# A change to a kernel

A Trainium2 kernel in Tile for eight cores. Each change is traced through the code before it is run; then its result is given, and at the end why.

## The inputs

From the reference program:

~~~python
D_MODEL = 1024
BATCH = 1
SEQ = 256
DEPTH = 2
N_MIXERS = 2
N_HEADS = 16
HEAD_DIM = D_MODEL // N_HEADS
Q_BLOCK = 128
CONV_WIDTH = 31
D_FF = 7 * D_MODEL // 2
N_EXPERTS = 8
TOP_K = 2
EPS = 1e-6
N_EVEN = (DEPTH + 1) // 2
N_ODD = DEPTH // 2
kernel_name = "fox_conformer_moe_hybrid"
_drawn_inputs = setup_float32
def setup_float32(seed: int = 0) -> dict:
    key = jax.random.key(0)
    ks = jax.random.split(key, 32)
    D, F, E, H, W = D_MODEL, D_FF, N_EXPERTS, N_HEADS, CONV_WIDTH
    nrm = lambda k, shape, fan_in: jax.random.normal(k, shape, jnp.float32) * (fan_in ** -0.5)
    gain = lambda k, shape: 1.0 + 0.02 * jax.random.normal(k, shape, jnp.float32)
    bias = lambda k, shape: 0.02 * jax.random.normal(k, shape, jnp.float32)
    return {
        "x": jax.random.normal(ks[0], (BATCH, SEQ, D), jnp.float32),
        "attn_norm": gain(ks[1], (N_EVEN, D)),
        "w_qkv": nrm(ks[2], (N_EVEN, D, 3 * D), D),
        "w_fgate": nrm(ks[3], (N_EVEN, D, H), D),
        "b_fgate": jax.random.uniform(ks[4], (N_EVEN, H), jnp.float32, 1.0, 4.0),
        "w_attn_out": nrm(ks[5], (N_EVEN, D, D), D),
        "conv_norm": gain(ks[6], (N_ODD, D)),
        "w_pw1": nrm(ks[7], (N_ODD, D, 2 * D), D),
        "b_pw1": bias(ks[8], (N_ODD, 2 * D)),
        "w_dw": nrm(ks[9], (N_ODD, W, D), W),
        "b_dw": bias(ks[10], (N_ODD, D)),
        "conv_ln_g": gain(ks[11], (N_ODD, D)),
        "conv_ln_b": bias(ks[12], (N_ODD, D)),
        "w_pw2": nrm(ks[13], (N_ODD, D, D), D),
        "b_pw2": bias(ks[14], (N_ODD, D)),
        "dense_norm": gain(ks[15], (N_EVEN, D)),
        "w_dense_gate": nrm(ks[16], (N_EVEN, D, F), D),
        "w_dense_up": nrm(ks[17], (N_EVEN, D, F), D),
        "w_dense_down": nrm(ks[18], (N_EVEN, F, D), F),
        "moe_norm": gain(ks[19], (N_ODD, D)),
        "w_router": nrm(ks[20], (N_ODD, D, E), D),
        "w_exp_gate": nrm(ks[21], (N_ODD, E, D, F), D),
        "w_exp_up": nrm(ks[22], (N_ODD, E, D, F), D),
        "w_exp_down": nrm(ks[23], (N_ODD, E, F, D), F),
        "final_norm": gain(ks[24], (D,)),
    }
def setup_float32(seed=0):
    import zlib
    import numpy as np
    out = dict(_drawn_inputs(seed))
    spreads = {}
    factors = {'b_pw1': 3.569, 'conv_ln_b': 2.685, 'final_norm': 2.851}
    for name, (base, spread) in spreads.items():
        noise = np.random.default_rng([zlib.crc32(name.encode()), seed]).standard_normal(out[name].shape)
        drawn = base * np.exp(spread * noise) if base else spread * noise
        out[name] = __import__('jax').numpy.asarray(drawn.astype(out[name].dtype))
    for name, factor in factors.items():
        out[name] = (out[name] * factor).astype(out[name].dtype)
    return out
def setup_inputs():
    return {k: jnp.asarray(v).astype(jnp.bfloat16) for k, v in setup_float32(0).items()}
~~~

## The kernel

This version passes the check below.

~~~python
from concourse import mybir
import concourse.bass as bass
BF = mybir.dt.bfloat16
F32 = mybir.dt.float32
I32 = mybir.dt.int32
ALU = mybir.AluOpType
ACT = mybir.ActivationFunctionType
AX = mybir.AxisListType
G8 = [list(range(8))]
EPS = 1e-6
KB = 1024
def input_shard_spec():
    a8 = ("core_a", "core_b", "hbm")
    return {
        "w_attn_out": (None, None, a8),
        "w_dense_gate": (None, None, a8),
        "w_dense_up": (None, None, a8),
        "w_dense_down": (None, a8, None),
        "w_exp_gate": (None, a8, None, None),
        "w_exp_up": (None, a8, None, None),
        "w_exp_down": (None, a8, None, None),
    }
def kernel(tc, ins, outs):
    nc = tc.nc
    v, s, t, g = nc.vector, nc.scalar, nc.tensor, nc.gpsimd
    out = outs[0]
    with tc.sbuf_pool(name="sb", bufs=1) as sb, tc.psum_pool(name="ps", bufs=8) as pp:
        TB = 8 * KB
        C0 = 21 * TB
        A0 = C0 + 6 * KB + 256
        def sbt(name, shape, dt, off):
            return sb.tile(shape, dt, name=name, offset=off)
        def bank(shape, dt=F32):
            return pp.tile(shape, dt, name="bank", tag="bank")
        coff = [C0]
        def const(name, shape, dt):
            n = 1
            for q in shape[1:]:
                n *= q
            n *= 4 if dt in (F32, I32, mybir.dt.uint32) else 2
            o = coff[0]
            coff[0] += (n + 31) // 32 * 32
            assert coff[0] <= A0, (name, coff[0] - A0)
            return sbt(name, shape, dt, o)
        ex = [sbt("ex%d" % i, [128, 2080], BF, A0 + 4160 * i) for i in range(3)]
        A1 = A0 + 3 * 4160
        with tc.collective(replica_groups=G8, shared_outs=[e[:] for e in ex], sems=10) as coll:
            body(tc, ins, out, sbt, bank, const, ex, A1, coll)
def body(tc, ins, out, sbt, bank, const, ex, A1, coll):
    nc = tc.nc
    v, s, t, g = nc.vector, nc.scalar, nc.tensor, nc.gpsimd
    TB = 8 * KB
    nex = [0]
    gate = []
    def send(o, i, **kw):
        sem = coll.sems[nex[0]]
        nex[0] += 1
        return sem, coll.remote_dma_broadcast_einops(o, i, remote_sem=sem, **kw)
    def recv(token, ap):
        coll.wait_inc(*token, acquire=[ap])
    def xchg(o, i, ap, loads=None, after=(), **kw):
        token = send(o, i, **kw)
        if loads is not None:
            gate.extend(after)
            loads()
        recv(token, ap[:])
    pid = nc.partition_id()
    last = []
    def sync_dep(d, on):
        tc.add_manual_dep(
            d.ins, on.ins.name, mybir.DependencyInfo(mybir.DependencyClass.Sync, mybir.DependencyReason.DATA), reason="pace"
        )
    def order(first, then):
        tc.add_manual_dep(
            then.ins, first.ins.name, mybir.DependencyInfo(mybir.DependencyClass.NoSync, mybir.DependencyReason.SCHED_ONLY), reason="order"
        )
        return then
    def ld(o, i, dep=5):
        d = nc.sync.dma_start(out=o, in_=i)
        if last:
            order(last[-1], d)
        if len(last) >= dep:
            sync_dep(d, last[-dep])
        while gate:
            sync_dep(d, gate.pop())
        last.append(d)
        return d
    def chain(*seq):
        for a, b in zip(seq, seq[1:]):
            order(a, b)
        return seq[-1]
    LNEXP, SILU = "natural_log_exp_and_others", "silu_and_others"
    def table(name, after):
        p = s.preload_act_table_set(name)
        if after is not None:
            order(after, p)
        return p
    pt = table(LNEXP, None)
    xt = sbt("xt", [128, 2, 1024], BF, 11 * TB)
    x_ = ins["x"][0].rearrange("(b p) d -> p b d", p=128)
    wq = sbt("wq", [128, 8, 386], BF, 15 * TB)
    qkv_ = ins["w_qkv"][0].rearrange("(k p) f -> p k f", p=128)
    arow = sbt("arow", [8, 128], BF, 10 * TB + 512)
    bfB = const("bfB", [128, 2], BF)
    for b in range(2):
        nc.sync.dma_start(out=xt[:, b], in_=x_[:, b])
    nc.scalar.dma_start(out=arow[:], in_=ins["attn_norm"][0].rearrange("(k p) -> k p", p=128))
    with nc.allow_non_contiguous_dma(reason="small"):
        nc.scalar.dma_start(
            out=wq[:, :, 384:386],
            in_=ins["w_fgate"][0].rearrange("(k p) f -> p k f", p=128)[:, :, bass.ds(pid * 2, 2)],
        )
        nc.scalar.dma_start(out=bfB[:], in_=ins["b_fgate"][0, bass.ds(pid * 2, 2)].partition_broadcast(128))
    for j in range(3):
        nc.sync.dma_start(out=wq[:, :, 128 * j : 128 * j + 128], in_=qkv_[:, :, bass.ds(pid * 128 + 1024 * j, 128)])
    vrow = sbt("vrow", [56, 128], BF, 10 * TB)
    crow = sbt("crow", [34, 128], BF, 10 * TB + 256)
    wrb = const("wrb", [128, 8, 8], BF)
    names = ["dense_norm", "conv_norm", "conv_ln_g", "conv_ln_b", "moe_norm", "b_pw2", "final_norm"]
    small = []
    for i, nm in enumerate(names):
        ap = ins[nm][:] if len(ins[nm].shape) == 1 else ins[nm][0]
        small.append((vrow[8 * i : 8 * i + 8, :], ap.rearrange("(k p) -> k p", p=128)))
    small.append((crow[0:31, :], ins["w_dw"][0][:, bass.ds(pid * 128, 128)]))
    small.append((crow[31:32, :], ins["b_dw"][0:1, bass.ds(pid * 128, 128)]))
    small.append((crow[32:34, :], ins["b_pw1"][0].rearrange("(h f) -> h f", h=2)[:, bass.ds(pid * 128, 128)]))
    small.append((wrb[:], ins["w_router"][0].rearrange("(k p) e -> p k e", p=128)))
    def lds(n=2):
        for _ in range(min(n, len(small))):
            o, i = small.pop(0)
            nc.sync.dma_start(out=o, in_=i)
    wo = sbt("wo", [128, 8, 128], BF, 14 * TB)
    ld(wo[:], ins["w_attn_out"][0].rearrange("(p k) f -> p k f", p=128))
    lds()
    wgu = sbt("wgu", [128, 8, 896], BF, 16 * TB)
    for j in range(2):
        for i, nm in enumerate(("w_dense_up", "w_dense_gate")):
            ld(
                wgu[:, 4 * j : 4 * j + 4, 448 * i : 448 * i + 448],
                ins[nm][0].rearrange("(k p) f -> p k f", p=128)[:, 4 * j : 4 * j + 4],
            )
            lds(3)
    wdn = sbt("wdn", [128, 4, 1024], BF, 18 * TB)
    wdn_ = ins["w_dense_down"][0]
    def ldn(c):
        r = 128 if c < 3 else 64
        ld(wdn[0:r, c], wdn_[128 * c : 128 * c + r])
    for j in range(3):
        ldn(j)
    pw1 = sbt("pw1", [128, 8, 256], BF, 14 * TB + 2 * KB)
    pw1_ = ins["w_pw1"][0].rearrange("(k p) f -> p k f", p=128)
    pw2 = sbt("pw2", [128, 8, 1024], BF, 19 * TB)
    pw2_ = ins["w_pw2"][0].rearrange("(k p) f -> p k f", p=128)
    wg_ = ins["w_exp_gate"][0, 0].rearrange("(k p) f -> p k f", p=128)
    wu_ = ins["w_exp_up"][0, 0].rearrange("(k p) f -> p k f", p=128)
    wd_ = ins["w_exp_down"][0, 0].rearrange("(c p) f -> p c f", p=128)
    eg, eu, ed = [], [], []
    expert = []
    for q in range(7):
        for nm, lst, w_, sl_ in (("eg", eg, wg_, 2 * q), ("eu", eu, wu_, 2 * q + 1)):
            a = [None]
            lst.append(a)
            for j in range(4):
                expert.append((a, "%s%d" % (nm, q), [128, 8, 512], sl_ * TB, (slice(2 * j, 2 * j + 2), slice(0, 512)), w_[:, 2 * j : 2 * j + 2, 512 * q : 512 * q + 512]))
    for q in range(7):
        a = [None]
        ed.append(a)
        for j in range(4):
            cs_, fs = (slice(j, j + 1), slice(0, 1024)) if q < 6 else (slice(0, 4), slice(256 * j, 256 * j + 256))
            expert.append((a, "ed%d" % q, [128, 4, 1024], (14 + q) * TB, (cs_, fs), wd_[:, 4 * q + cs_.start : 4 * q + cs_.stop, fs]))
    def lde(n):
        for _ in range(min(n, len(expert))):
            a, nm, shape, off, j, src = expert.pop(0)
            if a[0] is None:
                a[0] = sbt(nm, shape, BF, off)
            ld(a[0][:, j[0], j[1]], src)
    identf = const("identf", [128, 128], F32)
    g.memset(identf[:], 0.0)
    g.affine_select(out=identf[:], in_=identf[:], compare_op=ALU.not_equal, fill=1.0, base=0,
                    pattern=[[-1, 128]], channel_multiplier=1)
    identb = const("identb", [128, 128], BF)
    v.tensor_copy(identb[:], identf[:])
    ones = const("ones", [128, 128], BF)
    v.memset(ones[:], 1.0)
    onesm = const("onesm", [128, 128], BF)
    v.memset(onesm[:], 1.0 / 1024)
    tri = const("tri", [128, 256], BF)
    g.memset(tri[:], -1.0)
    g.affine_select(out=tri[:, 0:128], in_=tri[:, 0:128], compare_op=ALU.is_ge, fill=0.0, base=0,
                    pattern=[[1, 128]], channel_multiplier=-1)
    cmask = const("cmask", [128, 128], BF)
    g.memset(cmask[:], 0.0)
    g.affine_select(out=cmask[:], in_=cmask[:], compare_op=ALU.is_ge, fill=-1e30, base=0,
                    pattern=[[-1, 128]], channel_multiplier=1)
    ust = const("ust", [128, 128], BF)
    g.memset(ust[:], 1.0)
    g.affine_select(out=ust[:], in_=ust[:], compare_op=ALU.is_gt, fill=0.0, base=0,
                    pattern=[[1, 128]], channel_multiplier=-1)
    iotai = sbt("iotai", [128, 256], I32, 10 * TB + KB)
    g.iota(iotai[:], pattern=[[1, 256]], base=0, channel_multiplier=0)
    epsc = const("epsc", [128, 1], F32)
    v.memset(epsc[:], EPS)
    iotab = const("iotab", [128, 256], BF)
    g.tensor_copy(iotab[:], iotai[:])
    avp = bank([128, 8], BF)
    t.transpose(avp[:], arow[:], identb[0:8, 0:8])
    avec = const("avec", [128, 8], F32)
    v.tensor_copy(avec[:], avp[:])
    def bc(ap, n):
        return ap.unsqueeze(2).to_broadcast([ap.shape[0], ap.shape[1], n])
    def rsq(o, i, sc=1.0, after=None):
        a = s.activation(o, i, ACT.Ln, bias=epsc[0 : o.shape[0]], scale=sc)
        if after is not None:
            order(after, a)
        return s.activation(o, o, ACT.Exp, scale=-0.5)
    def spread(col, n, dst, eng=None):
        p_ = bank([128, 128 * n])
        for b in range(n):
            t.matmul(p_[:, 128 * b : 128 * b + 128], col[:, b : b + 1].to_broadcast([128, 128]), identf[:], start=True, stop=True)
        (eng or s.copy)(dst, p_[:])
    def warm(n, after, dst=None):
        d = bank([128, 256]) if dst is None else dst
        for _ in range(n):
            after = order(after, t.matmul(d[:] if dst is None else d, identb[:], tri[:], start=True, stop=True))
    xT = sbt("xT", [128, 8, 256], BF, 11 * TB + 4 * KB)
    xg = sbt("xg", [128, 8, 256], BF, 10 * TB + 2 * KB)
    ss = const("ss", [128, 2], F32)
    junk = sbt("junk", [128, 1024], BF, 9 * TB)
    tps = []
    for b in range(2):
        order(pt, s.activation(junk[:], xt[:, b], ACT.Square, accum_out=ss[:, b : b + 1]))
        tp = bank([128, 8, 128], BF)
        for k in range(8):
            t.transpose(tp[:, k], xt[:, b, 128 * k : 128 * k + 128], identb[:])
        v.tensor_tensor(xg[:, :, 128 * b : 128 * b + 128], tp[:], bc(avec[:], 128), ALU.mult)
        tps.append(tp)
    rst = const("rst", [128, 2], F32)
    rsq(rst[:], ss[:], 1.0 / 1024)
    for b in range(2):
        s.copy(xT[:, :, 128 * b : 128 * b + 128], tps[b][:])
    S0 = 12 * TB
    qT = sbt("qT", [128, 256], BF, S0)
    kT = sbt("kT", [128, 256], BF, S0 + 512)
    vv = sbt("vv", [128, 2, 128], BF, S0 + 1536)
    oo = sbt("oo", [128, 256], BF, S0 + 2048)
    ao = sbt("ao", [128, 256], BF, S0 + 3 * KB)
    zz = const("zz", [128, 2, 2], F32)
    za = const("za", [128, 2, 2], F32)
    zl = const("zl", [128, 2, 2], F32)
    lf = const("lf", [128, 2, 2], F32)
    lhi = const("lhi", [128, 2, 2], BF)
    llo = const("llo", [128, 2, 2], BF)
    zb = bank([128, 2, 2])
    for b in range(2):
        for k in range(8):
            t.matmul(zb[:, b], xg[:, k, 128 * b : 128 * b + 128], wq[:, k, 384:386], start=(k == 0), stop=(k == 7))
    for b in range(2):
        v.scalar_tensor_tensor(zz[:, b], zb[:, b], rst[:, b : b + 1], bfB[:], ALU.mult, ALU.add)
    s.activation(za[:], zz[:], ACT.Abs)
    s.activation(zl[:], za[:], ACT.Exp, scale=-1.0)
    s.activation(zl[:], zl[:], ACT.Ln, bias=1.0)
    rstA = sbt("rstA", [128, 256], F32, 9 * TB + 2 * KB)
    spread(rst, 2, rstA[:])
    v.scalar_tensor_tensor(lf[:], zz[:], 0.0, zl[:], ALU.min, ALU.subtract)
    v.tensor_copy(lhi[:], lf[:])
    v.tensor_tensor(llo[:], lf[:], lhi[:], ALU.subtract)
    qk = []
    for j in range(2):
        q = bank([128, 256])
        for k in range(8):
            t.matmul(q[:], wq[:, k, 128 * j : 128 * j + 128], xg[:, k], start=(k == 0), stop=(k == 7))
        qk.append(q)
        if j == 0:
            v.scalar_tensor_tensor(qT[:], q[:], 0.125, rstA[:], ALU.mult, ALU.mult)
        else:
            v.tensor_tensor(kT[:], q[:], rstA[:], ALU.mult)
    cells = [(h, b) for h in range(2) for b in range(2)]
    scs, pbs, sms, pfs = {}, {}, {}, {}
    for h, b in cells:
        hs = slice(64 * h, 64 * h + 64)
        w = 128 * (b + 1)
        sc = bank([128, 256])
        cols = [l[:, 0, h : h + 1].to_broadcast([128, 128]) for l in (lhi, llo)]
        t.matmul(sc[:, 0:w], cols[0], tri[:, 0:w], start=True, stop=False)
        t.matmul(sc[:, w - 128 : w], identb[:], cmask[:], start=False, stop=False, skip_group_check=True)
        if b == 1:
            for l in (lhi, llo):
                t.matmul(sc[:, 128:256], l[:, 1, h : h + 1].to_broadcast([128, 128]), tri[:, 0:128], start=False, stop=False, skip_group_check=True)
        t.matmul(sc[:, 0:w], cols[1], tri[:, 0:w], start=False, stop=False)
        t.matmul(sc[:, 0:w], qT[hs, 128 * b : 128 * b + 128], kT[hs, 0:w], start=False, stop=True)
        scs[h, b] = sc
        o = 13 * TB + 1536 + 1568 * (2 * h + b)
        pfs[h, b] = sbt("pf%d%d" % (h, b), [128, 256], F32, o)
        pbs[h, b] = sbt("pb%d%d" % (h, b), [128, 256], BF, o + 1024)
        sms[h, b] = sbt("sm%d%d" % (h, b), [128, 4], F32, o + 1536)
    for h, b in cells:
        w = 128 * (b + 1)
        sm = sms[h, b]
        v.tensor_reduce(sm[:, 0:1], scs[h, b][:, 0:w], AX.X, ALU.max, negate=True)
        s.activation(pfs[h, b][:, 0:w], scs[h, b][:, 0:w], ACT.Exp, bias=sm[:, 0:1], accum_out=sm[:, 1:2])
    vb = []
    for b in range(2):
        q = bank([128, 128])
        for k in range(8):
            t.matmul(q[:], xg[:, k, 128 * b : 128 * b + 128], wq[:, k, 256:384], start=(k == 0), stop=(k == 7))
        vb.append(q)
    for h, b in cells:
        w = 128 * (b + 1)
        sm = sms[h, b]
        v.reciprocal(sm[:, 2:3], sm[:, 1:2])
        v.tensor_scalar(pbs[h, b][:, 0:w], pfs[h, b][:, 0:w], sm[:, 2:3], None, ALU.mult)
    for b in range(2):
        s.activation(vv[:, b], vb[b][:], ACT.Copy, scale=rst[:, b : b + 1])
    for h in range(2):
        hs = slice(64 * h, 64 * h + 64)
        pts = sbt("pts%d" % h, [128, 3, 128], BF, 13 * TB + 768 * h)
        ptp = bank([128, 3, 128], BF)
        for b in range(2):
            for kb in range(b + 1):
                t.transpose(ptp[:, b + kb], pbs[h, b][:, 128 * kb : 128 * kb + 128], identb[:])
        v.tensor_copy(pts[:], ptp[:])
        po = bank([128, 256])
        t.matmul(po[:, 0:128], vv[:, 0], pts[:, 0], start=True, stop=True)
        t.matmul(po[:, 128:256], vv[:, 0], pts[:, 1], start=True, stop=False)
        lastmm = t.matmul(po[:, 128:256], vv[:, 1], pts[:, 2], start=False, stop=True)
        cpo = s.copy(oo[hs, :], po[hs, :])
    vecp = bank([128, 56], BF)
    t.transpose(vecp[:], vrow[:], identb[0:56, 0:56])
    vec = const("vec", [128, 7, 8], F32)
    v.tensor_copy(vec[:], vecp[:].rearrange("p (a k) -> p a k", k=8))
    V = {nm: vec[:, i] for i, nm in enumerate(names)}
    ccp = bank([128, 34], BF)
    t.transpose(ccp[:], crow[:], identb[0:34, 0:34])
    ccol = const("ccol", [128, 34], F32)
    v.tensor_copy(ccol[:], ccp[:])
    v.tensor_scalar(ccol[:, 0:31], ccol[:, 0:31], 0.5, None, ALU.mult)
    hb = const("hb", [128, 1], F32)
    v.tensor_scalar(hb[:], ccol[:, 33:34], 0.5, None, ALU.mult)
    def e3(i, f):
        return ex[i][:, 0 : 8 * f].rearrange("p (r f) -> p r f", f=f)
    oT = e3(0, 256)
    def l1():
        ldn(3)
        lde(2)
    warm(18, lastmm)
    xchg(oT, oo[:], ex[0], l1, (cpo,), repeat="R (q k) f -> S (R q) k f", sizes=dict(k=8))
    for k in range(8):
        v.tensor_scalar(wgu[:, k], wgu[:, k], V["dense_norm"][:, k : k + 1], None, ALU.mult)
    ap_ = bank([128, 256])
    for k in range(8):
        lastmm = t.matmul(ap_[:], wo[:, k], oT[:, k], start=(k == 0), stop=(k == 7))
    warm(24, lastmm)
    cpa = v.tensor_copy(ao[:], ap_[:])
    aT = e3(1, 256)
    def l2():
        for j in range(2):
            ld(pw1[:, :, 128 * j : 128 * j + 128], pw1_[:, :, bass.ds(pid * 128 + 1024 * j, 128)])
        for j in range(8):
            ld(pw2[:, j : j + 1], pw2_[:, j : j + 1])
        lde(7)
    xchg(aT, ao[:], ex[1], l2, (cpa,), repeat="R p f -> S p R f")
    x1 = sbt("x1", [128, 8, 256], BF, 9 * TB)
    sq = sbt("sq", [128, 8, 256], BF, 9 * TB + 4 * KB)
    for j in range(4):
        js = slice(2 * j, 2 * j + 2)
        v.tensor_tensor(x1[:, js], xT[:, js], aT[:, js], ALU.add)
        s.activation(sq[:, js], x1[:, js], ACT.Square)
    x1o = sbt("x1o", [128, 8, 32], F32, A1)
    g.tensor_tensor(x1o[:], xT[:, :, bass.ds(pid * 32, 32)], aT[:, :, bass.ds(pid * 32, 32)], ALU.add)
    wr = const("wr", [128, 8, 8], F32)
    g.tensor_tensor(wr[:], wrb[:], bc(V["moe_norm"], 8), ALU.mult)
    NV = 6
    dg = sbt("dg", [128, 31, 128], BF, 15 * TB)
    u = sbt("u", [128, 288], BF, 12 * TB + 4 * KB)
    g.memset(u[:, 0:32], 0.0)
    t_last = [None]
    def colsum(sqt, n, w, dst=None):
        p_ = bank([128, w]) if dst is None else dst
        for k in range(n):
            t_last[0] = t.matmul(p_[:] if dst is None else dst, onesm[:], sqt[:, k], start=(k == 0), stop=(k == n - 1))
        return p_
    rst1 = sbt("rst1", [128, 256], F32, 8 * TB + 6 * KB)
    act = sbt("act", [128, 4, 256], BF, 8 * TB + 4 * KB)
    def gu(i):
        p_ = bank([128, 256])
        for k in range(8):
            t.matmul(p_[:], wgu[:, k, 128 * i : 128 * i + 128], x1[:, k], start=(k == 0), stop=(k == 7))
        return p_
    r1c = const("r1c", [128, 2], F32)
    g.memset(act[64:128, 3], 0.0)
    g.memset(wdn[64:128, 3], 0.0)
    gs = sbt("gs", [128, 4, 256], F32, 8 * TB)
    lo, hi = slice(0, 64), slice(64, 128)
    def gshift(p_, c):
        if c > 0:
            v.tensor_tensor(gs[hi, c - 1], p_[lo], rst1[lo], ALU.mult)
        v.tensor_tensor(gs[lo, c], p_[hi], rst1[hi], ALU.mult)
    mix = gu(3)
    cs = bank([128, 2])
    for b in range(2):
        for k in range(8):
            t.matmul(cs[:, b : b + 1], sq[:, k, 128 * b : 128 * b + 128], onesm[:, 0:1], start=(k == 0), stop=(k == 7))
    pt = table(SILU, rsq(r1c[:], cs[:]))
    gp = gu(4)
    spread(r1c, 2, rst1[:], v.tensor_copy)
    gshift(mix, 0)
    gshift(gp, 1)
    for c in range(3):
        up = gu(c)
        asil = order(pt, s.activation(gs[:, c], gs[:, c], ACT.Silu))
        v.tensor_tensor(act[:, c], up[:], gs[:, c], ALU.mult)
        if c < 2:
            gshift(gu(5 + c), 2 + c)
        if c == 1:
            asil = order(pt, s.activation(gs[lo, 3], gs[lo, 3], ACT.Silu))
            v.tensor_tensor(act[lo, 3], mix[lo], gs[lo, 3], ALU.mult)
        for j in (range(NV, NV + 6), (), range(NV + 6, 31))[c]:
            order(asil, s.activation(dg[:, j], identb[:], ACT.Copy, scale=ccol[:, j : j + 1]))
    y = sbt("y", [128, 8, 8, 32], BF, 10 * TB + 2 * KB)
    for m in range(8):
        p_ = bank([128, 256])
        for c in range(4):
            f = (0, 1, 3, 2)[c]
            lastmm = t.matmul(p_[:], wdn[:, f, 128 * m : 128 * m + 128], act[:, f], start=(c == 0), stop=(c == 3))
        cpy = v.tensor_tensor(y[:, :, m, :], p_[:].rearrange("p (s t) -> p s t", t=32), rst1[:].rearrange("p (s t) -> p s t", t=32), ALU.mult)
    rc = e3(2, 256)
    xchg(rc, y[:].rearrange("p s m t -> p s (m t)"), ex[2], lambda: lde(6), (cpy,), rearrange="R P S F -> S P R F")
    pt = table(LNEXP, asil)
    gb = [bank([128, 2, 256]) for _ in range(4)]
    W = gb[3][:, 0]
    warm(22, lastmm, W)
    D = 18 * TB
    xs = bank([128, 256])
    for r in range(8):
        lastmm = t.matmul(xs[:], identb[:], rc[:, r], start=(r == 0), stop=(r == 7))
    warm(5, lastmm, W)
    x2 = sbt("x2", [128, 8, 32], F32, D)
    v.tensor_tensor(x2[:], xs[:].rearrange("p (k t) -> p k t", t=32), x1o[:], ALU.add)
    sq2 = sbt("sq2", [128, 8, 32], BF, D + KB)
    order(pt, s.activation(sq2[:], x2[:], ACT.Square))
    cs2 = colsum(sq2, 8, 32)
    warm(26, t_last[0], W)
    x2g = sbt("x2g", [128, 8, 32], F32, D + 2 * KB)
    v.tensor_tensor(x2g[:], x2[:], bc(V["conv_norm"], 32), ALU.mult)
    rst2 = const("rst2", [128, 32], F32)
    pt = table(SILU, rsq(rst2[:], cs2[:]))
    h2 = sbt("h2", [128, 8, 32], BF, D + KB + 512)
    cph = v.tensor_tensor(h2[:], x2g[:], rst2[:].unsqueeze(1).to_broadcast([128, 8, 32]), ALU.mult)
    hT = e3(0, 256)
    xchg(hT, h2[:].rearrange("p k t -> p (k t)"), ex[0], lambda: lde(10), (cph,), repeat="R p f -> S p R f")
    x3b = sbt("x3b", [128, 8, 32], F32, D + 2 * KB)
    ms = order(cph, v.tensor_tensor(x3b[:], x2[:], bc(V["b_pw2"], 32), ALU.add))
    for p_ in (gb[0][:], gb[1][:], gb[2][:], gb[3][:, 1]):
        ms = order(ms, v.memset(p_, 0.0))
    hk = hT.rearrange("p r (k t) -> p k r t", t=32)
    pab = []
    for half in (1, 0):
        p_ = bank([128, 256])
        for k in range(8):
            lastmm = t.matmul(p_[:].rearrange("p (r t) -> p r t", t=32), pw1[:, k, 128 * half : 128 * half + 128], hk[:, k], start=(k == 0), stop=(k == 7))
        pab.append(p_)
    warm(4, lastmm, W)
    th = sbt("th", [128, 256], F32, D + 3 * KB)
    order(pt, s.activation(th[:], pab[0][:], ACT.Tanh, scale=0.5, bias=hb[:]))
    th1 = sbt("th1", [128, 256], F32, D + 4 * KB)
    ath = s.activation(th1[:], th[:], ACT.Identity, bias=1.0)
    v.scalar_tensor_tensor(u[:, 32:288], pab[1][:], ccol[:, 32:33], th1[:], ALU.add, ALU.mult)
    pt = table(LNEXP, ath)
    cv = bank([128, 256])
    for j in range(NV, 31):
        if j == 28:
            early = lastmm
        lastmm = t.matmul(cv[:], dg[:, j], u[:, j + 2 : j + 258], start=(j == NV), stop=(j == 30))
    warm(12, lastmm, W)
    cacc = sbt("cacc", [128, 256], F32, D + 3 * KB)
    for j in range(NV):
        if j == 0:
            v.tensor_scalar(cacc[:], u[:, j + 2 : j + 258], ccol[:, j : j + 1], ccol[:, 31:32], ALU.mult, ALU.add)
        else:
            v.scalar_tensor_tensor(cacc[:], u[:, j + 2 : j + 258], ccol[:, j : j + 1], cacc[:], ALU.mult, ALU.add)
    cb_ = sbt("cb_", [128, 256], BF, D + 5 * KB)
    cpc = v.tensor_tensor(cb_[:], cv[:], cacc[:], ALU.add)
    cR = e3(1, 32)
    xchg(cR, cb_[:].rearrange("p (s t) -> p s t", t=32), ex[1], lambda: lde(13), (early,), rearrange="R P S F -> S P R F")
    xq = sbt("xq", [128, 8, 32], BF, D + KB)
    v.tensor_tensor(xq[:], cR, cR, ALU.mult)
    mp = bank([128, 2, 32])
    colsum(cR, 8, 32, mp[:, 0])
    colsum(xq, 8, 32, mp[:, 1])
    warm(14, t_last[0], W)
    mean = const("mean", [128, 32], F32)
    var = const("var", [128, 32], F32)
    rst3 = const("rst3", [128, 32], F32)
    xc = sbt("xc", [128, 8, 32], F32, D + 3 * KB)
    chain(
        v.tensor_copy(mean[:], mp[:, 0]),
        v.tensor_tensor(var[:], mean[:], mean[:], ALU.mult),
        v.tensor_tensor(var[:], mp[:, 1], var[:], ALU.subtract),
        v.tensor_scalar(var[:], var[:], 0.0, None, ALU.max),
        v.tensor_tensor(xc[:], cR, mean[:].unsqueeze(1).to_broadcast([128, 8, 32]), ALU.subtract),
        v.tensor_tensor(xc[:], xc[:], bc(V["conv_ln_g"], 32), ALU.mult),
    )
    pt = table(SILU, rsq(rst3[:], var[:], after=pt))
    v.tensor_tensor(xc[:], xc[:], rst3[:].unsqueeze(1).to_broadcast([128, 8, 32]), ALU.mult)
    v.tensor_tensor(xc[:], xc[:], bc(V["conv_ln_b"], 32), ALU.add)
    sl = sbt("sl", [128, 8, 32], BF, D + KB + 512)
    asl = order(pt, s.activation(sl[:], xc[:], ACT.Silu))
    pt = table(LNEXP, asl)
    p2 = bank([128, 8, 32])
    for m in range(8):
        for k in range(8):
            lastmm = t.matmul(p2[:, m], pw2[:, k, 128 * m : 128 * m + 128], sl[:, k], start=(k == 0), stop=(k == 7))
    warm(5, lastmm, W)
    x3 = sbt("x3", [128, 8, 32], F32, A1 + KB)
    v.tensor_tensor(x3[:], p2[:], x3b[:], ALU.add)
    sq3 = sbt("sq3", [128, 8, 32], BF, D + KB)
    order(pt, s.activation(sq3[:], x3[:], ACT.Square))
    h3b = sbt("h3b", [128, 8, 32], BF, D + 5 * KB)
    v.tensor_tensor(h3b[:], x3[:], bc(V["moe_norm"], 32), ALU.mult)
    def rowstat(o, q):
        p_ = bank([32, 1])
        for k in range(8):
            t.matmul(p_[:], q[:, k], onesm[:, 0:1], start=(k == 0), stop=(k == 7))
        rsq(o, p_[:])
    rst4 = const("rst4", [32, 1], F32)
    lgp = bank([32, 8])
    for k in range(8):
        t.matmul(lgp[:], x3[:, k], wr[:, k], start=(k == 0), stop=(k == 7))
    rowstat(rst4[:], sq3)
    hps = [bank([32, 4, 128], BF) for _ in range(2)]
    for k in range(8):
        lastmm = t.transpose(hps[k // 4][:, k % 4], h3b[:, k], identb[:])
    hf_ = [p_[:].rearrange("p k d -> p (k d)") for p_ in hps]
    pay = sbt("pay", [32, 1032], BF, D + 5 * KB + 512)
    mx = const("mx", [32, 8], F32)
    gg = const("gg", [32, 4], F32)
    ix = const("ix", [32, 8], mybir.dt.uint32)
    ixf = const("ixf", [32, 2], F32)
    cb = const("cb", [32, 2, 8], F32)
    va = chain(
        v.max(mx[:], lgp[:]),
        v.tensor_tensor(gg[:, 0:1], mx[:, 1:2], mx[:, 0:1], ALU.subtract),
        v.max_index(ix[:], mx[:], lgp[:]),
        v.tensor_copy(ixf[:], ix[:, 0:2]),
        v.tensor_scalar(pay[:, 0:512], hf_[0], rst4[:], None, ALU.mult),
        v.tensor_scalar(cb[:, 0], iotab[0:32, 0:8], ixf[:, 0:1], None, ALU.is_equal),
    )
    aex = s.activation(gg[:, 1:2], gg[:, 0:1], ACT.Exp, scale=rst4[:])
    cps = order(aex, s.activation(pay[:, 512:1024], hf_[1], ACT.Copy, scale=rst4[:]))
    cpp = chain(
        va,
        v.tensor_scalar(gg[:, 2:3], gg[:, 1:2], 1.0, None, ALU.add),
        v.tensor_scalar(cb[:, 1], iotab[0:32, 0:8], ixf[:, 1:2], gg[:, 1:2], ALU.is_equal, ALU.mult),
        v.reciprocal(gg[:, 3:4], gg[:, 2:3]),
        v.tensor_tensor(cb[:, 0], cb[:, 0], cb[:, 1], ALU.add),
        v.tensor_scalar(pay[:, 1024:1032], cb[:, 0], gg[:, 3:4], None, ALU.mult),
    )
    ha = ex[2][:, 0:2064].rearrange("p (b f) -> p b f", b=2)
    xchg(ha, pay[:], ex[2], lambda: lde(99), (cpp, cps), repeat="R (b p) f -> S (R p) b f", sizes=dict(b=2))
    pt = table(SILU, cps)
    warm(14, lastmm)
    mk = const("mk", [128, 2], F32)
    mkb = const("mkb", [128, 2], BF)
    cwb = const("cwb", [128, 2], BF)
    hw = ha[:, :, 1024:1032][:, :, bass.ds(pid, 1)].rearrange("p b e -> p (b e)")
    v.tensor_scalar(mkb[:], hw, 0.0, None, ALU.is_gt)
    v.tensor_scalar(mk[:], hw, 0.0, None, ALU.is_gt)
    ctp = bank([128, 1])
    pq = bank([128, 2])
    for b in range(2):
        t.matmul(ctp[:], ones[:], mkb[:, b : b + 1], start=(b == 0), stop=(b == 1))
    t.matmul(pq[:, 0:1], ust[:], mkb[:, 0:1], start=True, stop=True)
    t.matmul(pq[:, 1:2], ust[:], mkb[:, 1:2], start=True, stop=False)
    lastmm = t.matmul(pq[:, 1:2], ones[:], mkb[:, 0:1], start=False, stop=True)
    cn = const("cn", [1, 5], F32)
    cni = const("cni", [1, 5], I32)
    pos = const("pos", [128, 2], F32)
    P = sbt("P", [128, 2, 256], BF, A1 + 2 * KB)
    chain(
        v.tensor_scalar(cni[:, 0:1], ctp[0:1, :], 1.0, None, ALU.max),
        v.tensor_copy(pos[:], pq[:]),
        v.tensor_scalar(P[:, 0], iotab[:], pos[:, 0:1], mk[:, 0:1], ALU.is_equal, ALU.mult),
        v.tensor_scalar(P[:, 1], iotab[:], pos[:, 1:2], mk[:, 1:2], ALU.is_equal, ALU.mult),
        v.tensor_scalar(cn[:, 3:4], ctp[0:1, :], 128.0, 255.0, ALU.is_gt, ALU.mult),
        v.tensor_scalar(cni[:, 3:4], cn[:, 3:4], 1.0, None, ALU.add),
    )
    def shape(eng, i, shp):
        r = eng.shape_register(i)
        eng.move_shape([r], [shp])
        return r
    nt = t.value_load(cni[0:1, 0:1], min_val=1, max_val=256)
    sr = [shape(t, 0, [(1, nt)])]
    vr = [shape(v, 0, [(1, v.value_load(cni[0:1, 0:1], min_val=1, max_val=256)), (256, 2)])]
    ar = [shape(s, 0, [(1, s.value_load(cni[0:1, 0:1], min_val=1, max_val=256)), (256, 2)])]
    hg = e3(1, 256)
    first = True
    for k in range(8):
        p_ = gb[k // 2]
        for b in range(2):
            lastmm = t.matmul(p_[:, k % 2].shape_from_register(sr[0]), ha[:, b, 128 * k : 128 * k + 128], P[:, b].shape_from_register(sr[0]), start=(b == 0), stop=(b == 1))
        if k % 4 == 1:
            ve = v.tensor_copy(hg[:, k - 1 : k + 1].shape_from_register(vr[0]), p_[:].shape_from_register(vr[0]))
        elif k % 4 == 3:
            s.activation(hg[:, k - 1 : k + 1].shape_from_register(ar[0]), p_[:].shape_from_register(ar[0]), ACT.Copy)
    ea = sbt("ea", [128, 28, 256], BF, A1 + 4 * KB)
    db = [bank([128, 2, 256]) for _ in range(4)]
    PT = sbt("PT", [128, 2, 256], BF, A1 + 3 * KB)
    ws = const("ws", [128, 2], F32)
    for c in range(28):
        q, o = c // 4, 128 * (c % 4)
        p_ = gb[c % 4]
        for j, w_ in enumerate((eg, eu)):
            for k in range(8):
                lastmm = t.matmul(p_[:, j].shape_from_register(sr[0]), w_[q][0][:, k, o : o + 128], hg[:, k].shape_from_register(sr[0]), start=(k == 0), stop=(k == 7))
        sg = sbt("sg%d" % c, [128, 256], F32, A1 + 18 * KB + KB * (c % 3))
        asil = order(pt, s.activation(sg[:], p_[:, 0], ACT.Silu))
        ve = order(ve, v.tensor_tensor(ea[:, c], p_[:, 1], sg[:], ALU.mult))
        if c == 0:
            v.tensor_copy(cwb[:], hw)
            ptp = bank([128, 2, 2, 128], BF)
            for n in range(2):
                for b in range(2):
                    lastmm = order(lastmm, t.transpose(ptp[:, n, b], P[:, b, 128 * n : 128 * n + 128], identb[:]))
            ve = order(ve, v.tensor_copy(PT[:], ptp[:].rearrange("p n b t -> p n (b t)")))
            wsp = bank([128, 2])
            for n in range(2):
                for b in range(2):
                    lastmm = order(lastmm, t.matmul(wsp[:, n : n + 1], P[:, b, 128 * n : 128 * n + 128], cwb[:, b : b + 1], start=(b == 0), stop=(b == 1)))
            ve = order(ve, v.tensor_copy(ws[:], wsp[:]))
        if c in (3, 5, 7, 9):
            ve = order(ve, v.memset(db[(c - 3) // 2][:], 0.0))
    flag = (nt - 1) >> 7
    rs = [t.shape_register(i) for i in (1, 2, 3)]
    t.move_shape(rs, [[(1, flag * 127 + 1)], [(1, flag * 255 + 1)], [(1, 256 - ((nt + 176) >> 8) * 255)]])
    sr += rs
    vr += [shape(v, 1, [(1, v.value_load(cni[0:1, 3:4], min_val=1, max_val=256))])]
    ar += [shape(s, 1, [(1, s.value_load(cni[0:1, 3:4], min_val=1, max_val=256))])]
    yT = sbt("yT", [128, 8, 256], BF, 2 * TB)
    ye = sbt("ye", [128, 2, 1024], BF, 0)
    ot = sbt("ot", [128, 8, 8, 2, 16], BF, TB)
    ve = order(ve, v.memset(yT[:], 0.0))
    order(asil, s.copy(yT[0:1, 0, 0:1], identb[0:1, 1:2]))
    order(asil, s.copy(ye[0:1, 0, 0:1], identb[0:1, 1:2]))
    order(asil, s.copy(ot[0:1, 0, 0, 0, 0:1], identb[0:1, 1:2]))
    ve = order(ve, v.memset(ot[0:1, 0, 0, 0, 0:1], 0.0))
    ve = order(ve, v.memset(ye[:, 1], 0.0))
    def down(c, m):
        return t.matmul(db[m // 2][:, m % 2].shape_from_register(sr[0]), ed[c // 4][0][:, c % 4, 128 * m : 128 * m + 128], ea[:, c].shape_from_register(sr[0]), start=False, stop=(c == 27), skip_group_check=True)
    for c in range(24):
        for m in range(8):
            lastmm = down(c, m)
        if c >= 18:
            for _ in range(2):
                lastmm = order(lastmm, t.matmul(W.shape_from_register(sr[3]), identb[:], tri[:].shape_from_register(sr[3]), start=True, stop=True))
    pe = [lastmm]
    otv = ot[:].rearrange("p r m b t -> p r (m b t)")
    r2 = e3(0, 256)
    def scatter(j):
        ms_ = (2 * j, 2 * j + 1)
        sp = [bank([128, 2, 8, 16]) for _ in ms_]
        for n in range(2):
            for p_, m in zip(sp, ms_):
                o, i, w_ = p_[:].rearrange("p b r t -> p (b r t)"), PT[:, n], ye[:, n, 128 * m : 128 * m + 128]
                if n:
                    o, i = o.shape_from_register(sr[2]), i.shape_from_register(sr[2])
                pe.append(t.matmul(o, w_, i, start=(n == 0), stop=True, skip_group_check=(n == 1)))
        for p_, m in zip(sp, ms_):
            (v.tensor_copy if m % 2 else s.copy)(ot[:, :, m], p_[:].rearrange("p b r t -> p r b t"))
    for j in range(4):
        pe += [down(c, m) for c in range(24, 28) for m in (2 * j, 2 * j + 1)]
        if j:
            scatter(j - 1)
        o, i = yT[:, 2 * j : 2 * j + 2], db[j][:]
        if j % 2:
            v.tensor_copy(o.shape_from_register(vr[0]), i.shape_from_register(vr[0]))
        else:
            s.activation(o.shape_from_register(ar[0]), i.shape_from_register(ar[0]), ACT.Copy)
        for n in range(2):
            tq = bank([128, 2, 128], F32 if n else BF)
            for m in range(2):
                o, i = tq[:, m], yT[:, 2 * j + m, 128 * n : 128 * n + 128]
                if n:
                    pe.append(t.matmul(o.shape_from_register(sr[1]), i, identb[:].shape_from_register(sr[1]), start=True, stop=True))
                else:
                    pe.append(t.transpose(o, i, identb[:]))
            o, i = ye[:, n, 256 * j : 256 * j + 256], tq[:].rearrange("p m d -> p (m d)")
            if n:
                r = (vr if j % 2 == 0 else ar)[1]
                o, i = o.shape_from_register(r), i.shape_from_register(r)
            if j % 2 == 0:
                v.tensor_scalar(o, i, ws[:, n : n + 1], None, ALU.mult)
            else:
                s.activation(o, i, ACT.Copy, scale=ws[:, n : n + 1])
        if j == 2:
            tok = [send(r2[:, :, 0:128], otv[:, :, 0:128], rearrange="R P S F -> S P R F")]
    scatter(3)
    tok.append(send(r2[:, :, 128:256], otv[:, :, 128:256], rearrange="R P S F -> S P R F"))
    lastmm = chain(*pe)
    for h in range(2):
        recv(tok[h], r2[:, :, 128 * h : 128 * h + 128])
    E = 2 * TB
    warm(14, lastmm)
    pt = table(LNEXP, asil)
    x4 = sbt("x4", [128, 8, 32], F32, E)
    sq4 = sbt("sq4", [128, 8, 32], BF, E + KB)
    x5 = sbt("x5", [128, 8, 32], BF, E + 2 * KB)
    hv = [slice(0, 4), slice(4, 8)]
    xv = []
    for h in range(2):
        xf = bank([128, 128])
        for r in range(8):
            t.matmul(xf[:], identb[:], r2[:, r, 128 * h : 128 * h + 128], start=(r == 0), stop=(r == 7))
        xv.append(v.tensor_tensor(x4[:, hv[h]], xf[:].rearrange("p (k t) -> p k t", t=32), x3[:, hv[h]], ALU.add))
        order(pt, s.activation(sq4[:, hv[h]], x4[:, hv[h]], ACT.Square))
    fps = []
    for h in range(2):
        xv.append(v.tensor_tensor(x5[:, hv[h]], x4[:, hv[h]], bc(V["final_norm"][:, hv[h]], 32), ALU.mult))
    chain(*xv)
    rst5 = const("rst5", [32, 1], F32)
    rowstat(rst5[:], sq4)
    fo = sbt("fo", [32, 1024], BF, E + 3 * KB)
    for k0, k1 in ((0, 5), (5, 8)):
        fp = bank([32, k1 - k0, 128], BF)
        for k in range(k0, k1):
            t.transpose(fp[:, k - k0], x5[:, k], identb[:])
        fps.append(fp[:].rearrange("p k d -> p (k d)"))
    v.tensor_scalar(fo[:, 0:640], fps[0], rst5[:], None, ALU.mult)
    s.activation(fo[:, 640:1024], fps[1], ACT.Copy, scale=rst5[:])
    fa = ex[1][:, 0:2048].rearrange("p (b f) -> p b f", b=2)
    tok = [send(fa[:, b], fo[16 * b : 16 * b + 16], repeat="R p f -> S (R p) f") for b in range(2)]
    o4 = out[0].rearrange("(r b p) d -> r p b d", r=8, b=2)
    for b in range(2):
        recv(tok[b], fa[:, b])
        (nc.sync if b else nc.scalar).dma_start(out=o4[:, :, b], in_=fa[:, b])
~~~

## The check

Each version is built for the chip and then run in the instruction-level simulator with its race detector on. The run must end, and the outputs must be finite and agree with the reference within bounds. A version can fail by a data race, a semaphore race, a deadlock, NaN or inf, wrong values, a read of memory that it has not written, or a refusal by the build. The simulator fills memory that was never written with NaN and refuses most reads of bytes that still belong to an earlier tile. Tile gives a tile its slot at its first write; tiles of one tag take their slots in the order in which the code first writes them, while other ready work may be reordered; a deadlock over slots is found when the kernel is built.

## Change 1, to the kernel above

~~~diff
--- before.py
+++ after.py
@@ -652,29 +652,26 @@
         if c >= 18:
             for _ in range(2):
                 lastmm = order(lastmm, t.matmul(W.shape_from_register(sr[3]), identb[:], tri[:].shape_from_register(sr[3]), start=True, stop=True))
-    pe = [lastmm]
+    pe = []
+    first_down = lastmm
     otv = ot[:].rearrange("p r m b t -> p r (m b t)")
     r2 = e3(0, 256)
-    def scatter(j):
-        ms_ = (2 * j, 2 * j + 1)
-        sp = [bank([128, 2, 8, 16]) for _ in ms_]
-        for n in range(2):
-            for p_, m in zip(sp, ms_):
-                o, i, w_ = p_[:].rearrange("p b r t -> p (b r t)"), PT[:, n], ye[:, n, 128 * m : 128 * m + 128]
-                if n:
-                    o, i = o.shape_from_register(sr[2]), i.shape_from_register(sr[2])
-                pe.append(t.matmul(o, w_, i, start=(n == 0), stop=True, skip_group_check=(n == 1)))
-        for p_, m in zip(sp, ms_):
-            (v.tensor_copy if m % 2 else s.copy)(ot[:, :, m], p_[:].rearrange("p b r t -> p r b t"))
-    for j in range(4):
-        pe += [down(c, m) for c in range(24, 28) for m in (2 * j, 2 * j + 1)]
-        if j:
-            scatter(j - 1)
-        o, i = yT[:, 2 * j : 2 * j + 2], db[j][:]
-        if j % 2:
-            v.tensor_copy(o.shape_from_register(vr[0]), i.shape_from_register(vr[0]))
+    vs = {"v": [], "s": []}
+    def evac(e, o, i, scale=None):
+        if e == "v":
+            d = v.tensor_copy(o, i) if scale is None else v.tensor_scalar(o, i, scale, None, ALU.mult)
+        elif scale is None:
+            d = s.activation(o, i, ACT.Copy)
         else:
-            s.activation(o.shape_from_register(ar[0]), i.shape_from_register(ar[0]), ACT.Copy)
+            d = s.activation(o, i, ACT.Copy, scale=scale)
+        vs[e].append(d)
+    def last_down(j, e):
+        pe.extend(down(c, m) for c in range(24, 28) for m in (2 * j, 2 * j + 1))
+        for _ in range(2 if j < 3 else 0):
+            pe.append(t.matmul(W.shape_from_register(sr[3]), identb[:], tri[:].shape_from_register(sr[3]), start=True, stop=True))
+        r = (vr if e == "v" else ar)[0]
+        evac(e, yT[:, 2 * j : 2 * j + 2].shape_from_register(r), db[j][:].shape_from_register(r))
+    def turn(j, e):
         for n in range(2):
             tq = bank([128, 2, 128], F32 if n else BF)
             for m in range(2):
@@ -685,21 +682,53 @@
                     pe.append(t.transpose(o, i, identb[:]))
             o, i = ye[:, n, 256 * j : 256 * j + 256], tq[:].rearrange("p m d -> p (m d)")
             if n:
-                r = (vr if j % 2 == 0 else ar)[1]
+                r = (vr if e == "v" else ar)[1]
                 o, i = o.shape_from_register(r), i.shape_from_register(r)
-            if j % 2 == 0:
-                v.tensor_scalar(o, i, ws[:, n : n + 1], None, ALU.mult)
-            else:
-                s.activation(o, i, ACT.Copy, scale=ws[:, n : n + 1])
-        if j == 2:
-            tok = [send(r2[:, :, 0:128], otv[:, :, 0:128], rearrange="R P S F -> S P R F")]
+            evac(e, o, i, ws[:, n : n + 1])
+    def scatter(j):
+        ms_ = (2 * j, 2 * j + 1)
+        sp = [bank([128, 2, 8, 16]) for _ in ms_]
+        for n in range(2):
+            for p_, m in zip(sp, ms_):
+                o, i, w_ = p_[:].rearrange("p b r t -> p (b r t)"), PT[:, n], ye[:, n, 128 * m : 128 * m + 128]
+                if n:
+                    o, i = o.shape_from_register(sr[2]), i.shape_from_register(sr[2])
+                pe.append(t.matmul(o, w_, i, start=(n == 0), stop=True, skip_group_check=(n == 1)))
+        for p_, m, e in zip(sp, ms_, "sv"):
+            evac(e, ot[:, :, m], p_[:].rearrange("p b r t -> p r b t"))
+    mark = [0]
+    def part():
+        r = pe[mark[0] :]
+        mark[0] = len(pe)
+        return r
+    last_down(0, "s")
+    last_down(1, "v")
+    turn(0, "v")
+    last_down(2, "s")
+    turn(1, "s")
+    head = part()
+    last_down(3, "v")
+    d3 = part()
+    scatter(0)
+    s0 = part()
+    turn(2, "s")
+    t2 = part()
+    turn(3, "v")
+    t3 = part()
+    scatter(1)
+    s1 = part()
+    tok = [send(r2[:, :, 0:128], otv[:, :, 0:128], rearrange="R P S F -> S P R F")]
+    scatter(2)
     scatter(3)
+    s23 = part()
+    lastmm = chain(first_down, *head, *s0, *d3, *t2, *s1, *t3, *s23)
+    for e in "vs":
+        chain(*vs[e])
     tok.append(send(r2[:, :, 128:256], otv[:, :, 128:256], rearrange="R P S F -> S P R F"))
-    lastmm = chain(*pe)
     for h in range(2):
         recv(tok[h], r2[:, :, 128 * h : 128 * h + 128])
     E = 2 * TB
-    warm(14, lastmm)
+    warm(10, lastmm)
     pt = table(LNEXP, asil)
     x4 = sbt("x4", [128, 8, 32], F32, E)
     sq4 = sbt("sq4", [128, 8, 32], BF, E + KB)
~~~

### Trace

1. The hunks, in the diff's order.
 - `pe = []`, `first_down = lastmm`: the list of TensorE instructions no longer starts with the last instruction of the `c < 24` loop.
 - `evac` and `vs`: every PSUM evacuation of the tail goes through one helper and is recorded per engine, "v" or "s".
 - `last_down(j, e)`: the 8 `down` matmuls for c = 24..27 on `db[j]`, two filler matmuls into `W` (`gb[3][:, 0]`) when j < 3, then the `yT` evacuation.
 - `turn(j, e)`: two `tq` tiles of tag "bank", transposes of `yT`, evacuation into `ye`.
 - `scatter(j)`: two `sp` tiles of tag "bank", matmuls from `ye` and `PT`, evacuation into `ot`.
 - `part()` cuts `pe` into groups; the calls are reordered; the first `send` moves to after `scatter(1)`; a new `chain` over the groups; a chain per evacuating engine; `warm(14)` becomes `warm(10)`.

2. Operands of `evac`. For "v" without a scale it issues `tensor_copy`, with a scale `tensor_scalar(o, i, scale, None, ALU.mult)`. For "s" it is an ACTIVATE Copy, with `ws[:, n : n + 1]` as a [128, 1] scale. Inputs are PSUM tiles and outputs are SBUF, which both engines may do. Shape registers match the engine: `r = (vr if e == "v" else ar)[0]` and `[1]`. Both lists have two entries by then. This closes.

3. The fillers into `W`. Does writing `gb[3][:, 0]` after the gate phase disturb live data? The last readers of `gb[3]` are for c = 27 (27 % 4 = 3): `s.activation(sg[:], p_[:, 0], ACT.Silu)` and the product reading `p_[:, 1]`. `down(27, m)` reads `ea[:, 27]`, which that product writes, and the passing loop already writes `W` for c >= 18 with Tile tracking those reads. A `start=True` matmul clears written-bits over its own 2 KiB bank only, as the Trainium skill's PSUM page states. The `db` accumulations are separate tiles, and two live tiles never share a bank. This closes.

4. Slot count with `gb[3]` held longer. At `turn(0)` the live banks are at most `db[0..3]` and `gb[3]`, five of eight. The `tq` pair takes two, giving at most seven. `db[0]` and `db[1]` are freed by their `yT` evacuations. `turn(1)` comes after the last filler, the two of `last_down(2)`, so it has at least `gb[3]`'s slot in addition. No shortage by count.

5. Data for each group, in the chained TensorE order `first_down, head, s0, d3, t2, s1, t3, s23`.
 - head: `last_down(0)`, `last_down(1)`, `turn(0)`, `last_down(2)`, `turn(1)`. `turn(0)` reads `yT` rows 0, 1 from the "s" evacuation; `turn(1)` reads rows 2, 3 from "v".
 - s0 reads `ye[:, n, 0:256]`, from `turn(0)`. d3 writes `db[3]`.
 - t2 reads `yT` rows 4, 5, from `last_down(2)`.
 - s1 reads `ye[:, n, 256:512]`, from `turn(1)`.
 - t3 reads `yT` rows 6, 7, from `last_down(3)`, whose matmuls are d3.
 - s23 reads `ye` from `turn(2)` and `turn(3)`.
 Every producer group stands before its consumer, so there is no data cycle on TensorE.

6. Evacuation chains, which follow code order.
 - v: yT1, turn0 n0, turn0 n1, yT3, ot m1, turn3 n0, turn3 n1, ot m3, ot m5, ot m7.
 - s: yT0, yT2, turn1 n0, turn1 n1, ot m0, turn2 n0, turn2 n1, ot m2, ot m4, ot m6.
 Does s0 before d3 close a loop with v? `ot m1` waits for yT3, which waits for d3, which waits only for the s0 matmuls. The s0 matmuls need `ye` from turn0, earlier on v. No loop. `ot m3` waits for turn3's evacuations, which need t3, which the chain puts after the s1 matmuls; s1 does not wait on `ot m3`. No loop through data here either.

7. Slot order of tag "bank". Is the chained TensorE order the same as the order in which the code first writes the tiles? The code's order of calls that open banks is:
 - `turn(0)`, `turn(1)`, `scatter(0)`, `turn(2)`, `turn(3)`, `scatter(1)`, `scatter(2)`, `scatter(3)`.
 The chain's order of the same groups is:
 - turn 0, turn 1 (head), s0, t2, **s1, t3**, s23.
 Up to t2 the two agree; moving d3 behind s0 opens no bank. After t2 they disagree. `turn(3, "v")` with `t3 = part()` stands before `scatter(1)` with `s1 = part()` in the code, but `chain(..., *t2, *s1, *t3, *s23)` requires every s1 matmul before the first t3 transpose.

8. The consequence of that inversion. The check states that tiles of one tag are first written in the order in which the code writes them.
 - The first write of `sp` for m = 2 (`pe.append(t.matmul(o, w_, i, start=(n == 0), ...))` in `scatter(1)`, n = 0) must follow the first writes of both `tq` tiles of `turn(3)`.
 - The first write of `tq` in `turn(3)` (`t.transpose(o, i, identb[:])`, n = 0, m = 0) carries, through `chain`, an edge to the last instruction of s1. The s1 group includes that `sp` matmul.
 So t3 waits for s1 by the manual edge, and s1 waits for t3 by its place in the tag's order. Free banks do not help: the wait is for turn, not for room.

9. Can the cycle be avoided by a different tag or by an earlier write? Both `tq` and `sp` come from `bank(...)`, which fixes `tag="bank"`. Neither tile is written by anything other than the TensorE instructions in the groups. `order` uses `NoSync`, `SCHED_ONLY`, which emits no semaphore but still constrains the scheduler, where slots are allocated. The cycle stands on every schedule and does not depend on `nt`.

10. The old code for comparison: within each j it appended the downs, the scatter of j - 1 and the transposes to `pe` in code order, then chained `pe` unchanged, so the tag order and the chain could not disagree. The new split into `part()` groups removes that property.

11. Remaining places. The first `send` reads `otv[:, :, 0:128]`, which is m = 0..3, written by `scatter(0)` and `scatter(1)`, both in the code before it. Its semaphore index follows `nex` as before: the number and order of the `send` calls do not change. `scatter(2)` writes other columns of `ot`. `warm(10)` only drops fillers. All close.

12. Weighing. Operands, data dependencies, bank count and semaphores close. One fault remains, and it is certain: s1 and t3 wait on each other, the chain one way and the first-write order of tag "bank" the other. It would be met while the kernel is built, before any value exists. The main uncertainty is how strictly the tag order binds when a manual edge opposes it. The forecast is a deadlock over slots found by the build.

Verdict before the run: it deadlocks (chance of passing: 10 in 100).

### Result

The version deadlocked.

~~~text
concourse.bass_interp.DeadlockException: Deadlock detected!
Core 0, ins I-2116, InstMatmult from kernel.py::682 deadlocked waiting for instruction I-2128, InstMatmult from kernel.py::696 to start in instruction I-2116
Core 0, ins I-2117, InstMatmult from kernel.py::682 deadlocked waiting for instruction I-2116, InstMatmult from kernel.py::682 to start in instruction I-2117
Core 0, ins I-2118, InstTensorScalarPtr from kernel.py::662 deadlocked waiting for instruction I-2117, InstMatmult from kernel.py::682 to complete in instruction I-2118
Core 0, ins I-2118, InstTensorScalarPtr from kernel.py::662 deadlocked waiting for instruction I-2116, InstMatmult from kernel.py::682 to complete in instruction I-2118
Core 0, ins I-2120, InstMatmult from kernel.py::680 deadlocked waiting for instruction I-2116, InstMatmult from kernel.py::682 to start in instruction I-2120
Core 0, ins I-2120, InstMatmult from kernel.py::680 deadlocked waiting for instruction I-2117, InstMatmult from kernel.py::682 to start in instruction I-2120
Core 0, ins I-2121, InstMatmult from kernel.py::680 deadlocked waiting for instruction I-2120, InstMatmult from kernel.py::680 to start in instruction I-2121
Core 0, ins I-2122, InstTensorScalarPtr from kernel.py::662 deadlocked waiting for instruction I-2121, InstMatmult from kernel.py::680 to complete in instruction I-2122
Core 0, ins I-2122, InstTensorScalarPtr from kernel.py::662 deadlocked waiting for instruction 
~~~

## Trying a fix

Steps 7 and 8 found it. I-2116, a `turn(3)` transpose at 682, waits for I-2128, a `scatter(1)` matmul at 696; the reverse wait likely sits past the cut. Calling `scatter(1)` before `turn(3)` makes first-write order match the chain and preserves its intended order.

~~~diff
--- before.py
+++ after.py
@@ -714,8 +714,8 @@
     turn(2, "s")
     t2 = part()
+    scatter(1)
+    s1 = part()
     turn(3, "v")
     t3 = part()
-    scatter(1)
-    s1 = part()
     tok = [send(r2[:, :, 0:128], otv[:, :, 0:128], rearrange="R P S F -> S P R F")]
     scatter(2)
~~~

Banks are now first written as turn 0, turn 1, scatter 0, turn 2, scatter 1, turn 3, scatters 2 and 3, which is the chain's order. The vector list puts `ot` m = 3 before both `turn(3)` evacuations; it needs only s1, so no loop arises. `d3` still stands before `s0` in the code but opens no bank. The remaining risk is a slot wait tied to that inversion or a hidden second fault. Chance of passing: 82 in 100.

The patched version passed the check.

The run confirms the swap; it was not run on a chip. The patch cures the fault for the check and keeps the change and its TensorE order, giving up only the "v" list's place of `ot` m = 3 behind the `turn(3)` evacuations. The reverse wait was a guess at left-out lines. "it needs only s1" is too narrow: `chain(*vs[e])` also orders it after `ot` m = 1, hence after `yT` j = 3 and d3.

## Why change 1 failed

The rule that decides is the check's: tiles of one tag are first written in the order in which the code writes them. `bank` gives the `tq` and `sp` tiles one tag, so a manual TensorE chain may not turn two of their first writes round. Before the change, `pe` was chained as it was appended, so the two orders could not differ.

On a chip. The build stops while the instructions are being ordered, so no program exists and nothing reaches a chip.

The trace in hindsight. The forecast was right, and by the real cause. Steps 7 and 8 decided it: they listed the bank-opening calls, set them beside the chain and found only `s1` and `t3` swapped. Step 8's claim that the wait is "for turn, not for room" rests on the check's tag rule, since the printed message is cut before any wait of `scatter(1)` on `turn(3)`. Step 12's doubt, "how strictly the tag order binds when a manual edge opposes it", is settled by the stop together with the pass once the two calls changed places. The patched version keeps `evac`, `part()`, the fillers, both `chain(*vs[e])` calls and `warm(10, lastmm)`. It also keeps `s0` before `d3` in the chain against the code's order, which agrees with step 7 that this move opens no bank.

To carry over. When a change chains TensorE instructions in an order other than that of the code, list the first writes of each pool tag in both orders; two tiles of one tag that swap places make a cycle, even with slots free.
